# Hybrid layer: delta-rule recurrence, three-branch attention and gated feed-forward

A Trainium2 kernel in Tile, and a series of changes to it. Each change is traced through the code, then its result is given.

The kernel normalises 512 tokens, projects them with matmuls whose operands are split into high and low fp32r parts (`mm3`), and runs a list of jobs that prepare a chunked recurrence and the attention queries and keys. The recurrence goes over four 128-token steps: `stage_a(t)` builds the local matrices, and `stage_b(t - 1)` follows it in the code and carries the state `M` over 64-token chunks. Attention adds a compressed branch to two causal branches per query tile, and `accumulate` then holds eight PSUM banks for `w_out` and later for `w_down`. PE writes PSUM, ACT and DVE read it out, POOL does elementwise work in SBUF, and the sync queue issues the loads and stores. All SBUF and PSUM tiles come from tagged slots; the scheduler derives the waits from who reads and writes each tile.

## The inputs

The reference program's inputs, by name, type and shape:

~~~text
x: float32 [1, 512, 1024]
positions: int32 [1, 512]
norm_mix: float32 [1, 1024]
w_in: float32 [1, 1024, 3128]
mu_shift: float32 [1, 1824]
w0: float32 [1, 512]
w2: float32 [1, 64, 512]
a0: float32 [1, 512]
a2: float32 [1, 64, 512]
g2: float32 [1, 160, 512]
k_k: float32 [1, 512]
k_a: float32 [1, 512]
r_k: float32 [1, 8, 64]
lnx_w: float32 [1, 512]
lnx_b: float32 [1, 512]
pe_k: float32 [1, 32, 64]
wk1: float32 [1, 2048, 256]
bk1: float32 [1, 256]
wk2: float32 [1, 256, 64]
pe_v: float32 [1, 32, 64]
wv1: float32 [1, 2048, 256]
bv1: float32 [1, 256]
wv2: float32 [1, 256, 64]
w_out: float32 [1, 1024, 1024]
norm_ffn: float32 [1, 1024]
w_gate: float32 [1, 1024, 2816]
w_up: float32 [1, 1024, 2816]
w_down: float32 [1, 2816, 1024]
norm_final: float32 [1024]
~~~

## The kernel

This version passes the check below.

~~~python
import math
from contextlib import ExitStack
import concourse.bass as bass
import concourse.tile as tile
from concourse import mybir
from concourse._compat import with_exitstack
F32 = mybir.dt.float32
F32R = mybir.dt.float32r
BF16 = mybir.dt.bfloat16
I32 = mybir.dt.int32
AF = mybir.ActivationFunctionType
OP = mybir.AluOpType
AX = mybir.AxisListType
PSUM = bass.MemoryType.PSUM
S, D = 512, 1024
NT, KB = S // 128, D // 128
RW, NW = 512, 512
RCOLS, INC = 1824, 3128
DFF = 2816
HD = 64
NCH = S // 64
EPS, LNX_EPS = 1e-6, 64e-5
MASK = -1e30
DECAY = math.exp(-0.5)
INV_FREQ = [1.0, 0.1939227432012558, 0.03760603070259094, 0.007292664609849453, 0.0014142135623842478,
            0.00027424818836152554, 5.3182957344688475e-05, 1.0313385246263351e-05]
TWO_PI = 6.283185
def turn_parts(n, bits=12):
    from fractions import Fraction
    pi = Fraction(314159265358979323846264338327950288419716939937510582097494459, 10 ** 62)
    rest, parts, unit = 1 / (2 * pi), [], Fraction(1, 2 ** 14)
    for _ in range(n):
        q = int(rest / unit)
        parts.append(float(q * unit))
        rest -= q * unit
        unit /= 2 ** bits
    return parts
@with_exitstack
def hybrid_layer(ctx: ExitStack, tc: tile.TileContext, x, positions, norm_mix, w_in, mu_shift, w0, w2, a0, a2,
                 g2, k_k, k_a, r_k, lnx_w, lnx_b, pe_k, wk1, bk1, wk2, pe_v, wv1, bv1, wv2, w_out, norm_ffn,
                 w_gate, w_up, w_down, norm_final, out):
    nc = tc.nc
    PE, DVE, ACT, POOL = nc.tensor, nc.vector, nc.scalar, nc.gpsimd
    sb = ctx.enter_context(tc.tile_pool(name="sb", bufs=1))
    pp = ctx.enter_context(tc.tile_pool(name="pp", bufs=1, space=PSUM))
    PS_BUFS = {"mm": 3, "b": 1, "s": 2, "pt": 1, "o": 1}
    def ps(tag, shape=(128, 512), dtype=F32):
        return pp.tile(list(shape), dtype, name="ps_" + tag, tag=tag, bufs=PS_BUFS[tag])
    SB_BUFS = {"L": 4, "b8": 6, "t4": 3, "t2": 3, "wraw": 2, "whi": 2, "wlo": 2}
    def st(shape, tag, bufs=1, dtype=F32):
        return sb.tile(list(shape), dtype, name=tag, tag=tag, bufs=SB_BUFS.get(tag, bufs))
    xf = x.rearrange("b s d -> (b s) d")
    of = out.rearrange("b s d -> (b s) d")
    w_in, w_out, w_gate, w_up, w_down = (w.rearrange("l a b -> (l a) b") for w in (w_in, w_out, w_gate, w_up, w_down))
    def bcast_row(v):
        return bass.AP(tensor=v.tensor, offset=v.offset, ap=[[0, 128], [1, D]])
    def load(src, n):
        b = src.shape[0] // 128
        raw = st([128, 2048], "wraw")[:, 0:b * n].rearrange("p (k n) -> p k n", n=n)
        nc.sync.dma_start(raw, src.rearrange("(k p) n -> p k n", p=128))
        return raw
    kvw = RCOLS + NW
    ident = st([128, 128], "ident")
    POOL.memset(ident, 1.0)
    POOL.affine_select(ident, ident, pattern=[[1, 128]], compare_op=OP.is_equal, fill=0.0, base=0, channel_multiplier=-1)
    eps_t = st([128, 2], "eps")
    POOL.memset(eps_t[:, 0:1], EPS)
    POOL.memset(eps_t[:, 1:2], LNX_EPS)
    xt = st([128, NT, D], "L")
    gain = st([128, D], "t4")
    nc.sync.dma_start(xt[:, 0], xf[0:128])
    nc.sync.dma_start(gain, bcast_row(norm_mix))
    raw0 = load(w_in[:, kvw:kvw + 256], 256)
    for t in range(1, NT):
        nc.sync.dma_start(xt[:, t], xf[t * 128:(t + 1) * 128])
    raw1 = load(w_in[:, 1536:1792], 256)
    def split(src, hi, lo):
        ACT.activation(hi, src, AF.Copy)
        DVE.tensor_sub(lo, src, hi.bitcast(F32))
    def parts(raw):
        b, n = raw.shape[1:]
        hi = st([128, 2048], "whi", 2, F32R)
        lo = st([128, 2048], "wlo", 2, F32R)
        v = [t[:, 0:b * n].rearrange("p (k n) -> p k n", n=n) for t in (hi, lo)]
        with tc.high_priority():
            for k in range(0, b, max(b // 2, 1)):
                e = k + max(b // 2, 1)
                split(raw[:, k:e], v[0][:, k:e], v[1][:, k:e])
        return v
    def weights(src, n):
        return parts(load(src, n))
    def mm3(o, lh, ll, rh, rl, start, stop):
        PE.matmul(o, lh, rh, start=start, stop=False)
        PE.matmul(o, lh, rl, start=False, stop=False)
        PE.matmul(o, ll, rh, start=False, stop=stop)
    def rstd_of(src, tag):
        junk = st([128, D], "t2", dtype=BF16)
        ss = st([128, 3], tag + "ss", 4)
        ACT.activation(junk, src, AF.Square, accum_out=ss[:, 0:1])
        ACT.activation(ss[:, 1:2], ss[:, 0:1], AF.Sqrt, scale=1.0 / D, bias=eps_t[:, 0:1])
        DVE.reciprocal(ss[:, 2:3], ss[:, 1:2])
        return ss[:, 2:3]
    def norm_transposed(src, gain, hT, lT):
        xn2 = st([128, 2, D], "b8")
        for t in range(NT):
            s = src(t)
            r = rstd_of(s, "n")
            xn = xn2[:, t % 2]
            DVE.scalar_tensor_tensor(xn, s, r, gain, op0=OP.mult, op1=OP.mult)
            for k0 in range(0, KB, 4):
                p = ps("s")
                for k in range(4):
                    PE.transpose(p[:, k * 128:(k + 1) * 128], xn[:, (k0 + k) * 128:(k0 + k + 1) * 128], ident)
                pv = p.rearrange("p (k n) -> p k n", n=128)
                sl = slice(t * 128, (t + 1) * 128)
                split(pv, hT[:, k0:k0 + 4, sl], lT[:, k0:k0 + 4, sl])
            yield
    xh = st([128, KB, S], "L", dtype=F32R)
    xl = st([128, KB, S], "L", dtype=F32R)
    nt = norm_transposed(lambda t: xt[:, t], gain, xh, xl)
    next(nt)
    w0p = parts(raw0)
    for _ in nt:
        pass
    scr = st([128, 520], "t2")
    rows, per, posf4 = scr[0:64, 0:128], scr[0:32, 128:256], scr[0:4, 256:384]
    posi = scr[0:4, 384:512].bitcast(I32)
    POOL.memset(rows, 0.0)
    row0 = {}
    at = 0
    for name, v, n in (("mu", mu_shift, 14), ("w0", w0, 4), ("a0", a0, 4), ("k_k", k_k, 4), ("k_a", k_a, 4),
                       ("r_k", r_k, 4), ("lnx_w", lnx_w, 4), ("lnx_b", lnx_b, 4), ("bk1", bk1, 2), ("bv1", bv1, 2)):
        row0[name] = at
        nc.sync.dma_start(rows[at:at + n, :], bass.AP(tensor=v.tensor, offset=v.offset, ap=[[128, n], [1, 128]]))
        at += n
        if name == "mu":
            nc.sync.dma_start(rows[at:at + 1, 0:32], bass.AP(tensor=v.tensor, offset=v.offset + 1792, ap=[[32, 1], [1, 32]]))
            at += 1
    nc.sync.dma_start(posi, positions.rearrange("b (t p) -> (b t) p", p=128))
    posci = st([64, 1], "posci", dtype=I32)
    POOL.memset(posci, 0)
    for g in range(2):
        nc.sync.dma_start(posci[g * 32:g * 32 + 31], bass.AP(tensor=positions.tensor, offset=positions.offset + 31,
                                                               ap=[[16, 31], [1, 1]]))
    identb = st([128, 128], "identb", dtype=BF16)
    DVE.tensor_copy(identb, ident)
    ident2 = st([128, 64], "ident2")
    DVE.tensor_add(ident2, ident[:, 0:64], ident[:, 64:128])
    ones2 = st([128, 128], "ones2")
    POOL.memset(ones2, 0.0)
    POOL.memset(ones2[0:64, 0:64], 1.0)
    POOL.memset(ones2[64:128, 64:128], 1.0)
    negb = st([128, 128], "negb", dtype=BF16)
    POOL.memset(negb, 0.0)
    POOL.affine_select(negb, negb, pattern=[[-1, 128]], compare_op=OP.is_ge, fill=MASK, base=0, channel_multiplier=1)
    amask = st([128, 2, 64], "amask")
    POOL.memset(amask, 1.0)
    for c in range(2):
        h = amask[c * 64:(c + 1) * 64]
        POOL.affine_select(h[:, 0], h[:, 0], pattern=[[1, 64]], compare_op=OP.is_gt, fill=0.0, base=0, channel_multiplier=-1)
        POOL.affine_select(h[:, 1], h[:, 1], pattern=[[1, 64]], compare_op=OP.is_ge, fill=0.0, base=0, channel_multiplier=-1)
    smask = st([128, S], "smask")
    POOL.memset(smask, 1.0)
    POOL.memset(smask.rearrange("p (c t) -> p c t", t=64)[:, :, 0], 0.0)
    cvalid = st([128, NT, 32], "cvalid")
    POOL.memset(cvalid, 1.0)
    POOL.affine_select(cvalid, cvalid, pattern=[[128, NT], [-16, 32]], compare_op=OP.is_ge, fill=0.0, base=-31, channel_multiplier=1)
    POOL.memset(cvalid[:, :, 31], 0.0)
    cneg = st([128, NT, 32], "cneg")
    DVE.tensor_scalar(cneg, cvalid, -MASK, MASK, op0=OP.mult, op1=OP.add)
    epair = st([128, 2, 64], "epair")
    POOL.memset(epair, 1.0)
    for p in range(2):
        POOL.affine_select(epair[:, p], epair[:, p], pattern=[[-2, 64]], compare_op=OP.is_equal, fill=0.0, base=-p, channel_multiplier=1)
    lora = st([128, RW], "lora")
    nc.sync.dma_start(lora[0:64], w2.rearrange("l a b -> (l a) b"))
    nc.sync.dma_start(lora[64:128], a2.rearrange("l a b -> (l a) b"))
    g2m = g2.rearrange("l a b -> (l a) b")
    g2a = st([128, RW], "g2a")
    g2b = st([32, RW], "g2b")
    nc.sync.dma_start(g2a, g2m[0:128])
    nc.sync.dma_start(g2b, g2m[128:160])
    wc2 = st([128, 2, 2, 64], "wc2")
    for a, w in enumerate((wk2, wv2)):
        nc.sync.dma_start(wc2[:, a], w.rearrange("l (u p) d -> p (l u) d", p=128))
    pet = st([128, 2, 16], "pet")
    for a, w in enumerate((pe_k, pe_v)):
        nc.sync.dma_start(per[a * 16:(a + 1) * 16], w.rearrange("l (j q) d -> (l j) (q d)", q=2))
    pt = ps("pt")
    PE.transpose(pt[:, 0:64], rows, ident[0:64, 0:64])
    cs = st([128, 64], "cs")
    DVE.tensor_copy(cs, pt[:, 0:64])
    PE.transpose(pt[:, 64:96], per, ident[0:32, 0:32])
    DVE.tensor_copy(pet.rearrange("p a j -> p (a j)"), pt[:, 64:96])
    def col(name, i):
        return cs[:, row0[name] + i:row0[name] + i + 1]
    omu = st([128, 15], "omu")
    DVE.tensor_scalar(omu, cs[:, 0:15], -1.0, 1.0, op0=OP.mult, op1=OP.add)
    oka = st([128, 4], "oka")
    DVE.tensor_scalar(oka, cs[:, row0["k_a"]:row0["k_a"] + 4], -1.0, 1.0, op0=OP.mult, op1=OP.add)
    DVE.tensor_copy(posf4, posi)
    rsc = st([128, 13, 40], "t2")
    rsc = [rsc[:, i].rearrange("p (t f) -> p t f", f=8) for i in range(13)]
    ang = rsc[0]
    pos = st([128, 5], "pos")
    POOL.memset(pos, 0.0)
    PE.transpose(pt[:, 96:100], posf4, ident[0:4, 0:4])
    DVE.tensor_copy(pos[:, 0:4], pt[:, 96:100])
    DVE.tensor_copy(pos[0:64, 4:5], posci)
    invf = st([128, 8], "invf")
    for j, f in enumerate(INV_FREQ):
        POOL.memset(invf[:, j:j + 1], f)
    POOL.tensor_tensor(ang, pos[:, :, None].to_broadcast([128, 5, 8]), invf[:, None, :].to_broadcast([128, 5, 8]), op=OP.mult)
    hi_, lo_, y_, z_, acc, t_ = rsc[1:7]
    POOL.tensor_scalar(y_, ang, 4097.0, None, op0=OP.mult)
    POOL.tensor_sub(z_, y_, ang)
    POOL.tensor_sub(hi_, y_, z_)
    POOL.tensor_sub(lo_, ang, hi_)
    POOL.memset(acc, 0.0)
    def mod(v, magic):
        POOL.tensor_scalar(z_, v, magic, None, op0=OP.add)
        POOL.tensor_scalar(t_, z_, -magic, None, op0=OP.add)
        POOL.tensor_sub(v, v, t_)
    ONE = 1.5 * 2.0 ** 23
    for a in (hi_, lo_):
        for n, p in enumerate(turn_parts(5)):
            POOL.tensor_scalar(y_, a, p, None, op0=OP.mult)
            if n == 0:
                mod(y_, 1.5 * 2.0 ** 35)
            mod(y_, ONE)
            POOL.tensor_add(acc, acc, y_)
    mod(acc, ONE)
    cosf, sp, cp = rsc[7:10]
    POOL.tensor_scalar(cosf, acc, 0.25, None, op0=OP.add)
    mod(cosf, ONE)
    rope = st([128, 2, 5, 16], "rope")
    ACT.activation(sp, acc, AF.Sin, scale=TWO_PI)
    ACT.activation(cp, cosf, AF.Sin, scale=TWO_PI)
    for o in (0, 8):
        POOL.tensor_copy(rope[:, 0, :, o:o + 8], cp)
    POOL.tensor_scalar(rope[:, 1, :, 0:8], sp, -1.0, None, op0=OP.mult)
    POOL.tensor_copy(rope[:, 1, :, 8:16], sp)
    ropeq = st([128, 2, 4, 16], "ropeq")
    POOL.tensor_scalar(ropeq, rope[:, :, 0:4], 0.125, None, op0=OP.mult)
    def proj_tile(w, c0, m=128):
        p = ps("mm")
        for k in range(KB):
            mm3(p[0:m], w[0][:, k, c0:c0 + m], w[1][:, k, c0:c0 + m], xh[:, k], xl[:, k], k == 0, k == KB - 1)
        return p
    def proj_tok(w, t):
        n = w[0].shape[2]
        p = ps("mm")
        sl = slice(t * 128, (t + 1) * 128)
        for k in range(KB):
            mm3(p[:, 0:n], xh[:, k, sl], xl[:, k, sl], w[0][:, k], w[1][:, k], k == 0, k == KB - 1)
        return p[:, 0:n]
    def mix(p, j, o, m=128):
        tm = st([128, S + 1], "t2")
        POOL.memset(tm[0:m, 0:1], 0.0)
        ACT.activation(tm[0:m, 1:S + 1], p[0:m], AF.Copy, scale=cs[0:m, j:j + 1])
        DVE.scalar_tensor_tensor(o, p[0:m], omu[0:m, j:j + 1], tm[0:m, 0:S], op0=OP.mult, op1=OP.add)
    def rotate(o, src, tab, n, scale=1.0):
        m = src.shape[0]
        ACT.activation(o[:, :, 16:64], src[:, :, 16:64], AF.Copy, scale=scale)
        ta = st([128, 8, 16], "rot", 2)[0:m, 0:n]
        tb = st([128, 8, 16], "rot", 2)[0:m, 0:n]
        cosv, sinv = tab
        DVE.tensor_mul(ta, src[:, :, 0:16], cosv[:, None, :].to_broadcast([m, n, 16]))
        for a in (0, 8):
            DVE.tensor_mul(tb[:, :, a:a + 8], src[:, :, 8 - a:16 - a], sinv[:, None, a:a + 8].to_broadcast([m, n, 8]))
        POOL.tensor_add(o[:, :, 0:16], ta, tb)
    def ch(v):
        return v.rearrange("p (c t) -> p c t", t=64)
    T = {}
    def job_cmp(w):
        ctok = st([128, NT, 4, 64], "t4")
        for t in range(NT):
            ACT.activation(ctok[:, t].rearrange("p h d -> p (h d)"), proj_tok(w, t), AF.Copy)
        xk = st([128, 2, 2, 256], "t4")
        for a in range(2):
            p = ps("s", (128, 2, 256))
            for t in range(NT):
                for g in range(2):
                    for q in range(2):
                        PE.matmul(p[q * 64:q * 64 + 64, g, t * 64:t * 64 + 64], ctok[:, t, a * 2 + g], epair[:, q], start=True, stop=True)
            ACT.activation(xk[:, a], p, AF.Copy)
        T["xk"] = xk
    def job_lat(w):
        wa = st([128, S], "t2")
        mix(proj_tile(w, 0), 12, wa)
        gl = st([128, S], "gl")
        mix(proj_tile(w, 128), 13, gl)
        ACT.activation(wa[0:64], wa[0:64], AF.Tanh)
        sig = st([128, 4, S], "b8")
        ah = st([128, 4, S], "b8")
        for i in range(4):
            for o, b, q in ((sig, "w0", 0), (ah, "a0", 64)):
                p = ps("s")
                PE.matmul(p, lora[q:q + 64, i * 128:(i + 1) * 128], wa[q:q + 64], start=True, stop=True)
                ACT.activation(o[:, i], p, AF.Sigmoid, bias=col(b, i))
        ACT.activation(gl, gl, AF.Sigmoid)
        for i in range(4):
            DVE.tensor_tensor_scan(sig[:, i], smask, sig[:, i], 0.0, OP.mult, OP.add)
        T.update(cum=sig, ah=ah, gl=gl)
    def job_tail(w):
        p = proj_tile(w, 0, 56)
        gt = st([56, S], "gt")
        mix(p, 14, gt[0:32], 32)
        ACT.activation(gt[0:32], gt[0:32], AF.Sigmoid)
        ACT.activation(gt[32:56], p[32:56], AF.Sigmoid)
        gates = st([128, NT, 24], "gates")
        p = ps("pt")
        for t in range(NT):
            PE.transpose(p[:, t * 64:t * 64 + 56], gt[:, t * 128:(t + 1) * 128], ident[0:56, 0:56])
        DVE.tensor_copy(gates, p[:, 0:256].rearrange("p (t c) -> p t c", c=64)[:, :, 32:56])
        T.update(gt=gt, gates=gates)
        ep = st([128, 4, NCH, 65], "b8")
        POOL.memset(ep[:, :, :, 0], 1.0)
        em = st([128, 4, S], "b8")
        for i in range(4):
            ACT.activation(ep[:, i, :, 1:65], ch(T["cum"][:, i]), AF.Exp, scale=-DECAY)
            ACT.activation(em[:, i], T["cum"][:, i], AF.Exp, scale=DECAY)
        dend = st([128, 4, NCH], "dend")
        DVE.tensor_copy(dend, ep[:, :, :, 64])
        T.update(ep=ep, em=em, dend=dend)
    def head_rows(src, i, tag):
        p = ps(tag, (128, NT, 2))
        for t in range(NT):
            PE.matmul(p[:, t], src[:, t * 128:t * 128 + 128], ones2[:, 0:128:64], start=True, stop=True)
        return p
    def job_k(half):
        def f(w):
            if half == 0:
                T["rar"] = st([128, 4, 2, S], "L")
                T["tb"] = st([128, 2, 4, S], "L")
                T["rk"] = st([128, 4, S], "b8")
                T["rb"] = st([128, 4, S], "b8")
            ep, em, ah = T["ep"], T["em"], T["ah"]
            for j in range(2):
                i = half * 2 + j
                kx, sq, kn, tk = (T["tb"][:, i % 2, n] for n in range(4))
                mix(proj_tile(w, j * 128), 4 + i, kx)
                ACT.activation(sq, kx, AF.Square, scale=col("k_k", i))
                p = head_rows(sq, i, "s")
                rn = st([128, NT, 2], "rn", 2)
                DVE.tensor_scalar(rn, p, 1e-24, None, op0=OP.max)
                ACT.activation(rn, rn, AF.Sqrt)
                DVE.reciprocal(rn, rn)
                rx = sq.rearrange("p (t q d) -> p t q d", t=NT, q=2)
                ACT.activation(rx, rn[:, :, :, None].to_broadcast([128, NT, 2, 64]), AF.Copy)
                p = ps("s")
                for t in range(NT):
                    PE.transpose(p[:, t * 128:t * 128 + 128], rx[:, t].rearrange("p q d -> p (q d)"), ident)
                DVE.scalar_tensor_tensor(kn, kx, col("k_k", i), p, op0=OP.mult, op1=OP.mult)
                DVE.tensor_mul(ch(T["rar"][:, i, 0]), ch(kn), ep[:, i, :, 0:64])
                bt = sq
                DVE.scalar_tensor_tensor(bt, kn, -1.0, ah[:, i], op0=OP.mult, op1=OP.mult)
                DVE.tensor_mul(T["rb"][:, i], bt, em[:, i])
                POOL.tensor_scalar(tk, ah[:, i], col("k_a", i), oka[:, i:i + 1], op0=OP.mult, op1=OP.add)
                POOL.tensor_mul(tk, tk, kx)
                POOL.tensor_mul(T["rk"][:, i], tk, em[:, i])
        return f
    def job_r(half):
        def f(w):
            for j in range(2):
                i = half * 2 + j
                rx = st([128, S], "t2")
                mix(proj_tile(w, j * 128), i, rx)
                DVE.tensor_mul(ch(T["rar"][:, i, 1]), ch(rx), T["ep"][:, i, :, 1:65])
            if half == 1:
                solve()
        return f
    def solve():
        rar, rb = T["rar"], T["rb"]
        abc = st([128, NT, 8, 2, 64], "L")
        for t in range(NT):
            for par in range(2):
                p = ps("s", (128, 4, 128))
                q = slice(par * 64, par * 64 + 64)
                for i in range(4):
                    for c in range(2):
                        s0 = t * 128 + c * 64
                        PE.matmul(p[c * 64:c * 64 + 64, i], rb[q, i, s0:s0 + 64], rar[q, i, :, s0:s0 + 64], start=True, stop=True)
                DVE.tensor_mul(abc[:, t].rearrange("p (i q) a s -> p i q (a s)", q=2)[:, :, par], p,
                               amask.rearrange("p a s -> p (a s)")[:, None, :].to_broadcast([128, 4, 128]))
        blk = st([128, 32, 32], "t4")
        for q in range(4):
            nc.sync.dma_start(dblk[32 * q:32 * q + 32].rearrange("m s t -> s m t"),
                              abc[32 * q:32 * q + 32].rearrange("p t h a s -> p (t h) a s")[:, :, 0, 32 * (q % 2):32 * (q % 2) + 32])
        nc.sync.dma_start(blk, dblk)
        inv = st([128, 32, 32], "t4")
        POOL.memset(inv, 0.0)
        invd = inv.rearrange("p a b -> p (a b)")
        POOL.memset(bass.AP(tensor=invd.tensor, offset=invd.offset, ap=[list(invd.ap[0]), [33, 32]]), 1.0)
        tsol = st([128, 256], "t2")
        for s in range(31):
            n = 31 - s
            tv = tsol[:, 0:(s + 1) * n].rearrange("p (a b) -> p a b", b=n)
            DVE.tensor_mul(tv, inv[:, 0:s + 1, s:s + 1].to_broadcast([128, s + 1, n]),
                           blk[:, s:s + 1, s + 1:32].to_broadcast([128, s + 1, n]))
            DVE.tensor_add(inv[:, 0:s + 1, s + 1:32], inv[:, 0:s + 1, s + 1:32], tv)
        nc.sync.dma_start(dinv, inv)
        for i in range(4):
            POOL.tensor_mul(ch(rb[:, i]), ch(rb[:, i]), T["dend"][:, i, :, None].to_broadcast([128, NCH, 64]))
        T["abc"] = abc
    def job_v(half):
        def f(w):
            if half == 0:
                T["rv"] = st([128, 4, S], "b8")
            for j in range(2):
                i = half * 2 + j
                mix(proj_tile(w, j * 128), 8 + i, T["rv"][:, i])
        return f
    def job_kv(b):
        def f(w):
            if b == 0:
                T["kA"] = st([128, 2, 2, S], "b8", dtype=F32R)
                T["kB"] = st([128, 2, S], "kB", dtype=F32R)
                vp = st([128, 2, 1024], "b8")
                T["vtok"] = vp[:, 0].rearrange("p (t b g d) -> p t b g d", t=NT, b=2, g=2)
                T["pg"] = vp[:, 1].rearrange("p (c a i d) -> p c a i d", c=2, a=2, i=4)
            for t in range(NT):
                tl = slice(t * 128, t * 128 + 128)
                p = proj_tok(w, t).rearrange("p (h d) -> p h d", d=64)
                kt = st([128, 2, 64], "kt", 2)
                for o, h0 in ((kt, 0), (T["vtok"][:, t, b], 2)):
                    rotate(o, p[:, h0:h0 + 2], (rope[:, 0, t], rope[:, 1, t]), 2)
                k2 = st([128, 3, 2, 64], "t2", dtype=F32R)
                for a in range(2):
                    ACT.activation(k2[:, 0:2, a], kt, AF.Copy)
                DVE.tensor_sub(k2[:, 2], kt, k2[:, 0:2, 0].bitcast(F32))
                p = ps("s", (128, 4, 128))
                for h in range(3):
                    PE.transpose(p[:, h], k2[:, h].rearrange("p a d -> p (a d)").bitcast(F32), ident)
                ACT.activation(T["kA"][:, b, :, tl], p[:, 0:2], AF.Copy)
                ACT.activation(T["kB"][:, b, tl], p[:, 2], AF.Copy)
        return f
    def job_q(half):
        def f(w):
            if half == 0:
                T["qtok"] = st([128, NT, 8, 64], "b8")
            for t in range(NT):
                p = proj_tok(w, t).rearrange("p (h d) -> p h d", d=64)
                rotate(T["qtok"][:, t, half * 4:half * 4 + 4], p, (ropeq[:, 0, t], ropeq[:, 1, t]), 4, 0.125)
        return f
    dr = ctx.enter_context(tc.tile_pool(name="dr", bufs=1, space=bass.MemoryType.DRAM))
    dblk = dr.tile([128, 32, 32], F32, name="dblk")
    dinv = dr.tile([128, 32, 32], F32, name="dinv")
    def cols(c0, n=256):
        return lambda: load(w_in[:, c0:c0 + n], n)
    def load_tail():
        raw = st([128, 2048], "wraw")[:, 0:448].rearrange("p (k n) -> p k n", n=56)
        nc.sync.dma_start(raw[:, :, 0:32], w_in[:, 1792:1824].rearrange("(k p) n -> p k n", p=128))
        nc.sync.dma_start(raw[:, :, 32:56], w_in[:, 3104:3128].rearrange("(k p) n -> p k n", p=128))
        return raw
    jobs = [(None, job_cmp), (None, job_lat), (load_tail, job_tail),
            (cols(512), job_k(0)), (cols(768), job_k(1)), (cols(0), job_r(0)), (cols(256), job_r(1)),
            (cols(1024), job_v(0)), (cols(1280), job_v(1)),
            (cols(kvw + 256), job_kv(0)), (cols(kvw + 512), job_kv(1)), (cols(RCOLS), job_q(0)), (cols(RCOLS + 256), job_q(1))]
    raws = [raw1]
    w = w0p
    for n, (_, f) in enumerate(jobs):
        if n + 2 < len(jobs):
            raws.append(jobs[n + 2][0]())
        wn = parts(raws.pop(0)) if n + 1 < len(jobs) else None
        f(w)
        w = wn
    xk = T["xk"]
    hidT = st([128, 2, 2, 64], "hidT")
    for a, (w1, b1) in enumerate(((wk1, "bk1"), (wv1, "bv1"))):
        win = st([128, 16, 2, 32], "t4")
        POOL.memset(win[:, :, :, 31], 0.0)
        for j in range(16):
            DVE.tensor_scalar(win[:, j, :, 0:31], xk[:, a, :, j:j + 241:8], pet[:, a, j:j + 1], None, op0=OP.add)
        w1m = w1.rearrange("l a b -> (l a) b")
        ph = [ps("s"), ps("s")]
        for half in range(2):
            w1r = load(w1m[half * 1024:half * 1024 + 1024], 256)
            for u in range(2):
                for j in range(8):
                    jj = half * 8 + j
                    PE.matmul(ph[u][:, 0:64], w1r[:, j, u * 128:u * 128 + 128],
                              win[:, jj].rearrange("p g n -> p (g n)"), start=jj == 0, stop=jj == 15)
        for u in range(2):
            sg = st([128, 64], "rot", 2)
            ACT.activation(sg, ph[u][:, 0:64], AF.Sigmoid, bias=col(b1, u))
            DVE.scalar_tensor_tensor(hidT[:, a, u], ph[u][:, 0:64], col(b1, u), sg, op0=OP.add, op1=OP.mult)
    p = ps("s")
    for u in range(2):
        PE.matmul(p[0:64, 0:64], hidT[:, 0, u], wc2[:, 0, u], start=u == 0, stop=u == 1)
    kct = st([64, 1, 64], "t2")
    rotate(kct, p[0:64, 0:64].rearrange("p (h d) -> p h d", h=1), (rope[0:64, 0, 4], rope[0:64, 1, 4]), 1)
    vcb = st([128, 2, 4, 64], "lora")
    POOL.memset(vcb, 0.0)
    for g in range(2):
        p = ps("s")
        rep = st([128, 2, 4, 32], "t2")
        ACT.activation(rep, hidT[:, 1, :, None, g * 32:g * 32 + 32].to_broadcast([128, 2, 4, 32]), AF.Copy)
        for u in range(2):
            PE.matmul(p[:, 0:64], rep[:, u].rearrange("p a n -> p (a n)"), wc2[:, 1, u], start=u == 0, stop=u == 1)
        for h in range(4):
            DVE.tensor_copy(vcb[h * 32:h * 32 + 32, g, h], p[h * 32:h * 32 + 32, 0:64])
    rar, abc, rb, rk_, rv, dend, gl, gt = (T[n] for n in ("rar", "abc", "rb", "rk", "rv", "dend", "gl", "gt"))
    akd = st([128, 8, 2, 128], "whi")
    rbx = st([128, 2, 8, 128], "whi")
    ybz = st([128, 2, 8, 128], "wlo")
    ybd, az = ybz[:, 0], ybz[:, 1]
    P = az
    qt2 = st([128, 2048], "wlo")
    Q = qt2[:, 0:1024].rearrange("p (h n) -> p h n", h=8)
    sk, rh0 = (qt2[:, 1024 + 512 * i:1536 + 512 * i].rearrange("p (i s) -> p i s", i=4) for i in range(2))
    wuv = st([128, 2048], "wraw")
    WU = wuv[:, 0:1024].rearrange("p (h n) -> p h n", h=8)
    vt, bt = (wuv[:, 1024 + 512 * i:1536 + 512 * i].rearrange("p (h n) -> p h n", h=8) for i in range(2))
    krys = st([128, 4, 512], "wraw")
    kt = krys[:, 0].rearrange("p (h n) -> p h n", h=8)
    tmpA, tmpB, rh1 = (krys[:, i].rearrange("p (i s) -> p i s", i=4) for i in (1, 2, 3))
    rhs = rh0, rh1
    mst = st([128, 2, 4, 64], "smask")
    for z in (akd, rbx, ybd):
        POOL.memset(z, 0.0)
    rbd, b12 = rbx[:, 0], rbx[:, 1]
    yrn = st([128, 2, 4, S], "L")
    yr, yn = yrn[:, 0], yrn[:, 1]
    pgt = [[[T["pg"][:, c, a] for c in range(2)] for a in range(2)],
           [[yn[:, :, 256 + a * 128 + c * 64:320 + a * 128 + c * 64] for c in range(2)] for a in range(2)]]
    def stage_a(t):
        tl = slice(t * 128, t * 128 + 128)
        for q in range(4):
            nc.sync.dma_start(ybd[32 * q:32 * q + 32, :, 32 * q:32 * q + 32],
                              dinv[32 * q + t * 8:32 * q + t * 8 + 8].rearrange("h r s -> r h s"))
        for c in range(2):
            cr = slice(c * 64, c * 64 + 64)
            ACT.activation(rbd[cr, :, cr], abc[cr, t, :, 1], AF.Copy)
            ACT.activation(b12[c * 64:c * 64 + 32, :, c * 64 + 32:c * 64 + 64], abc[c * 64:c * 64 + 32, t, :, 0, 32:64], AF.Copy)
        for par in range(2):
            p = ps("mm", (128, 4, 128))
            q = slice(par * 64, par * 64 + 64)
            for i in range(4):
                for c in range(2):
                    s0 = t * 128 + c * 64
                    PE.matmul(p[c * 64:c * 64 + 64, i], rk_[q, i, s0:s0 + 64], rar[q, i, :, s0:s0 + 64], start=True, stop=True)
            for c in range(2):
                cr = slice(c * 64, c * 64 + 64)
                DVE.tensor_mul(akd.rearrange("p (i q) a s -> p i q a s", q=2)[cr, :, par, :, cr], p[cr].rearrange("p i (a s) -> p i a s", a=2),
                               amask[cr, None].to_broadcast([64, 4, 2, 64]))
        dv = dend[:, :, 2 * t:2 * t + 2, None].to_broadcast([128, 4, 2, 64])
        DVE.tensor_mul(sk.rearrange("p i (c s) -> p i c s", c=2), rk_[:, :, tl].rearrange("p i (c s) -> p i c s", c=2), dv)
        for src, o in ((rar[:, :, 0, tl], az[:, :, 0:64]), (rv[:, :, tl], vt), (rb[:, :, tl], bt), (sk, kt)):
            p = ps("mm", (128, 4, 128))
            for i in range(4):
                PE.transpose(p[:, i], src[:, i], ident)
            pv = p.rearrange("p i (q d) -> p (i q) d", q=2)
            if o is vt:
                vs = st([128, 8], "vs", 2)
                DVE.tensor_reduce(vs, pv, axis=AX.X, op=OP.add)
                DVE.scalar_tensor_tensor(o, vs[:, :, None].to_broadcast([128, 8, 64]), -1.0 / 64, pv, op0=OP.mult, op1=OP.add)
            else:
                ACT.activation(o, pv, AF.Copy)
        p = ps("mm", (128, 8, 64))
        for h in range(8):
            PE.matmul(p[:, h], akd[:, h, 0], vt[:, h], start=True, stop=True)
        ACT.activation(az[:, :, 64:128], p, AF.Copy)
        for l, r, o in ((ybd, az, Q), (b12, Q, P), (ybd, P, WU)):
            for h0 in (0, 4):
                p = ps("mm", (128, 4, 128))
                for h in range(4):
                    PE.matmul(p[:, h], l[:, h0 + h], r[:, h0 + h], start=True, stop=True)
                if o is WU:
                    DVE.tensor_add(o[:, h0:h0 + 4], p, Q[:, h0:h0 + 4])
                else:
                    ACT.activation(o[:, h0:h0 + 4], p, AF.Copy)
        p = ps("mm", (128, 4, 128))
        for h in range(8):
            i, q = h // 2, slice((h % 2) * 64, (h % 2) * 64 + 64)
            PE.matmul(p[q, i], WU[:, h, 0:64], rbd[:, h], start=True, stop=True)
        rh = rhs[t % 2]
        DVE.tensor_add(rh, p, rar[:, :, 1, tl])
        p = ps("mm", (128, 4, 128))
        for h in range(8):
            i, q = h // 2, slice((h % 2) * 64, (h % 2) * 64 + 64)
            PE.matmul(p[q, i], vt[:, h], akd[:, h, 1], start=True, stop=False)
            PE.matmul(p[q, i], WU[:, h, 64:128], rbd[:, h], start=False, stop=True)
        ACT.activation(yr[:, :, tl], p, AF.Copy)
        pgs = pgt[t % 2]
        for c in range(2):
            cg = 2 * t + c
            cr = slice(c * 64, c * 64 + 64)
            p = ps("mm", (128, 2, 4, 64))
            for h in range(8):
                i, q = h // 2, slice((h % 2) * 64, (h % 2) * 64 + 64)
                PE.matmul(p[q, 0, i], WU[cr, h, 0:64], bt[cr, h], start=True, stop=True)
                PE.matmul(p[q, 1, i], bt[cr, h], WU[cr, h, 64:128], start=True, stop=False)
                PE.matmul(p[q, 1, i], kt[cr, h], vt[cr, h], start=False, stop=True)
            phi, gam = pgs[0][c], pgs[1][c]
            POOL.tensor_mul(phi, ident2[:, None, :].to_broadcast([128, 4, 64]), dend[:, :, cg:cg + 1].to_broadcast([128, 4, 64]))
            DVE.tensor_add(phi, phi, p[:, 0])
            ACT.activation(gam, p[:, 1], AF.Copy)
        return rh, pgs
    def stage_b(t, rh, pgs, M):
        tl = slice(t * 128, t * 128 + 128)
        ys = yr[:, :, tl]
        for c in range(2):
            cg = 2 * t + c
            cr = slice(c * 64, c * 64 + 64)
            phi, gam = pgs[0][c], pgs[1][c]
            if M is None:
                M = mst[:, 0]
                ACT.activation(M, gam, AF.Copy)
                continue
            Mn = mst[:, cg % 2]
            for par in range(2):
                q = slice(par * 64, par * 64 + 64)
                pm = ps("b", (128, 4, 64))
                for i in range(4):
                    PE.matmul(pm[q, i], phi[q, i], M[q, i], start=True, stop=True)
                DVE.tensor_add(Mn[q], pm[q], gam[q])
            for par in range(2):
                q = slice(par * 64, par * 64 + 64)
                py = ps("b", (128, 4, 64))
                for i in range(4):
                    PE.matmul(py[q, i], M[q, i], rh[q, i, cr], start=True, stop=True)
                DVE.tensor_add(ys[q, :, cr], py[q], ys[q, :, cr])
            M = Mn
        ACT.activation(tmpA, ys, AF.Square)
        p = ps("b", (128, 4, 2))
        for i in range(4):
            PE.matmul(p[:, i], tmpA[:, i], ones2[:, 0:128:64], start=True, stop=True)
        rn = st([128, NT, 2], "rn", 2)
        ACT.activation(rn, p, AF.Sqrt, scale=1.0 / 64, bias=eps_t[:, 1:2])
        DVE.reciprocal(rn, rn)
        p = ps("b", (128, 4, 128))
        ACT.activation(tmpA.rearrange("p i (q d) -> p i q d", q=2), rn[:, :, :, None].to_broadcast([128, NT, 2, 64]), AF.Copy)
        for i in range(4):
            PE.transpose(p[:, i], tmpA[:, i], ident)
        yc = ys
        DVE.tensor_mul(yc, ys, p)
        for i in range(4):
            DVE.scalar_tensor_tensor(tmpB[:, i], rar[:, i, 1, tl], col("r_k", i), rk_[:, i, tl], op0=OP.mult, op1=OP.mult)
        p = ps("b", (128, 4, 128))
        PE.matmul(p, ones2, tmpB, start=True, stop=True)
        DVE.tensor_mul(tmpB, p, rv[:, :, tl])
        def cb(name):
            return cs[:, row0[name]:row0[name] + 4, None].to_broadcast([128, 4, 128])
        DVE.tensor_mul(yc, yc, cb("lnx_w"))
        POOL.tensor_add(tmpB, tmpB, cb("lnx_b"))
        DVE.tensor_add(yc, yc, tmpB)
        p = ps("b", (128, 4, 128))
        for i in range(4):
            PE.matmul(p[:, i], g2a[:, i * 128:i * 128 + 128], gl[:, tl], start=True, stop=False)
            PE.matmul(p[:, i], g2b[:, i * 128:i * 128 + 128], gt[0:32, tl], start=False, stop=True)
        DVE.tensor_mul(yc, yc, p)
        return M
    M = None
    prev = None
    for t in range(NT):
        cur = stage_a(t)
        if prev is not None:
            M = stage_b(t - 1, *prev, M)
        prev = cur
    stage_b(NT - 1, *prev, M)
    qtok, vtok, gates, kA, kB = (T[n] for n in ("qtok", "vtok", "gates", "kA", "kB"))
    qT = st([128, 8, S], "L", dtype=F32R)
    kcA = st([128, 2, 64], "kcA", dtype=F32R)
    kc2 = st([64, 4, 64], "t2", dtype=F32R)
    for a in range(2):
        ACT.activation(kc2[:, a], kct[:, 0], AF.Copy)
    for a in range(2):
        DVE.tensor_sub(kc2[:, 2 + a], kct[:, 0], kc2[:, 0].bitcast(F32))
    p = ps("s")
    for a in range(2):
        PE.transpose(p[:, a * 64:a * 64 + 64], kc2[:, 2 * a:2 * a + 2].rearrange("p a d -> p (a d)").bitcast(F32), ident[0:64, 0:64])
    kcA0 = st([128, 64], "invf")
    POOL.memset(kcA0, 0.0)
    ACT.activation(kcA[:, 0], p[:, 0:64], AF.Copy)
    DVE.tensor_copy(kcA[:, 1], kcA0)
    for g in range(2):
        gs = slice(g * 64, g * 64 + 64)
        ACT.activation(kcA[gs, 1, g * 32:g * 32 + 32], p[gs, 64 + g * 32:96 + g * 32], AF.Copy)
    for t in range(NT):
        q2 = st([128, 8, 2, 64], "t4", 1, F32R)
        for g in range(2):
            hs = slice(g * 4, g * 4 + 4)
            ACT.activation(q2[:, hs, g], qtok[:, t, hs], AF.Copy)
            DVE.tensor_sub(q2[:, hs, 1 - g], qtok[:, t, hs], q2[:, hs, g].bitcast(F32))
            p = ps("s", (128, 4, 128))
            for h in range(4):
                PE.transpose(p[:, h], q2[:, g * 4 + h].rearrange("p a d -> p (a d)").bitcast(F32), ident)
            ACT.activation(qT[:, hs, t * 128:t * 128 + 128], p, AF.Copy)
    for t in range(NT):
        n = (t + 1) * 128
        ql = slice(t * 128, t * 128 + 128)
        gv = gates[:, t].rearrange("p (h b) -> p b h", b=3)
        yt = st([128, 8, 64], "t2")
        for b in range(3):
            den = st([128, 8], "den", 2)
            po = ps("o", (128, 8, 64))
            if b == 0:
                pc = ps("s", (128, 8, 32))
                for h in range(8):
                    g = h // 4
                    for a in range(2):
                        PE.matmul(pc[:, h], qT[:, h, ql], kcA[:, a, g * 32:g * 32 + 32], start=a == 0, stop=a == 1)
                sc = st([128, 8, 32], "t2")
                mx = st([128, 8], "mx", 2)
                DVE.tensor_add(sc, pc, cneg[:, t, None, :].to_broadcast([128, 8, 32]))
                DVE.tensor_reduce(mx, sc, axis=AX.X, op=OP.max)
                DVE.tensor_sub(sc, sc, mx[:, :, None].to_broadcast([128, 8, 32]))
                ACT.activation(sc, sc, AF.Exp)
                DVE.tensor_reduce(den, sc, axis=AX.X, op=OP.add)
                POOL.tensor_mul(sc, sc, cvalid[:, t, None, :].to_broadcast([128, 8, 32]))
                p = ps("pt", (128, 2, 128))
                for g in range(2):
                    PE.transpose(p[:, g], sc[:, g * 4:g * 4 + 4].rearrange("p h n -> p (h n)"), ident)
                pcT = st([128, 2, 128], "t2")
                ACT.activation(pcT, p, AF.Copy)
                for g in range(2):
                    PE.matmul(po[:, g * 4:g * 4 + 4], pcT[:, g], vcb[:, g].rearrange("p h d -> p (h d)"), start=True, stop=True)
            else:
                for h in range(8):
                    g = h // 4
                    pS = ps("s")
                    gs = slice(g * 64, g * 64 + 64)
                    PE.matmul(pS[:, 0:n], qT[:, h, ql], kA[:, b - 1, g, 0:n], start=True, stop=False)
                    PE.matmul(pS[:, 0:n], qT[gs, h, ql], kB[gs, b - 1, 0:n], start=False, stop=False)
                    PE.matmul(pS[:, t * 128:n], identb, negb, start=False, stop=True)
                    m = st([128, 1], "m", 8)
                    DVE.tensor_reduce(m, pS[:, 0:n], axis=AX.X, op=OP.max, negate=True)
                    prt = st([128, 2, S], "t4")
                    pr, pTs = prt[:, 0], prt[:, 1]
                    ACT.activation(pr[:, 0:n], pS[:, 0:n], AF.Exp, bias=m, accum_out=den[:, h:h + 1])
                    pT = ps("pt")
                    for j in range(t + 1):
                        PE.transpose(pT[:, j * 128:j * 128 + 128], pr[:, j * 128:j * 128 + 128], ident)
                    if h % 2:
                        DVE.tensor_copy(pTs[:, 0:n], pT[:, 0:n])
                    else:
                        ACT.activation(pTs[:, 0:n], pT[:, 0:n], AF.Copy)
                    for j in range(t + 1):
                        PE.matmul(po[:, h], pTs[:, j * 128:j * 128 + 128], vtok[:, j, b - 1, g], start=j == 0, stop=j == t)
            coef = st([128, 8], "coef", 2)
            DVE.reciprocal(coef, den)
            DVE.tensor_mul(coef, coef, gv[:, b])
            cv = coef[:, :, None].to_broadcast([128, 8, 64])
            if b == 0:
                DVE.tensor_mul(yt, po, cv)
            else:
                y2 = st([128, 8, 64], "t2")
                DVE.tensor_mul(y2, po, cv)
                POOL.tensor_add(yt, yt, y2)
        p = ps("pt", (128, 4, 128))
        for k in range(4):
            PE.transpose(p[:, k], yt[:, 2 * k:2 * k + 2].rearrange("p h d -> p (h d)"), ident)
        ACT.activation(yn[:, :, ql], p, AF.Copy)
    x2 = st([128, NT, D], "L")
    nc.sync.dma_start(x2, xf.rearrange("(t p) d -> p t d", p=128))
    gain2 = st([128, D], "t4")
    nc.sync.dma_start(gain2, bcast_row(norm_ffn))
    ORDER = ["s", "s", "pt", "o", "b", "mm", "mm", "mm"]
    def accumulate(hi, lo, w, blocks):
        banks = [ps(o) for o in ORDER]
        for k0 in range(0, blocks, 2):
            wh, wl = weights(w[k0 * 128:k0 * 128 + 256], D)
            for t in range(NT):
                for f in range(2):
                    for k in range(2):
                        a, b = hi(k0 + k, t), lo(k0 + k, t)
                        mm3(banks[t * 2 + f], a, b, wh[:, k, f * 512:f * 512 + 512], wl[:, k, f * 512:f * 512 + 512],
                            k0 + k == 0, k0 + k == blocks - 1)
        return banks
    def jit(src):
        ring = st([128, 4, 2, S], "L", dtype=F32R)
        done = {}
        def part(j):
            def f(k, t):
                if k not in done:
                    done[k] = ring[:, k % 4]
                    split(src(k), done[k][:, 0], done[k][:, 1])
                return done[k][:, j, t * 128:t * 128 + 128]
            return f
        return part(0), part(1)
    banks = accumulate(*jit(lambda k: (yr if k < 4 else yn)[:, k % 4]), w_out, 8)
    for t in range(NT):
        for f in range(2):
            sl = slice(f * 512, f * 512 + 512)
            DVE.tensor_add(x2[:, t, sl], banks[t * 2 + f], x2[:, t, sl])
    fh = st([128, KB, S], "L", dtype=F32R)
    fl = st([128, KB, S], "L", dtype=F32R)
    for _ in norm_transposed(lambda t: x2[:, t], gain2, fh, fl):
        pass
    NF = DFF // 128
    hid = []
    for f in range(0, NF, 4):
        h4 = st([128, 4, S], "b8")
        hid += [h4[:, i] for i in range(4)]
    for f0 in range(0, NF, 2):
        pg = []
        gw = weights(w_gate[:, f0 * 128:f0 * 128 + 256], 256)
        uw = weights(w_up[:, f0 * 128:f0 * 128 + 256], 256)
        for j in range(2):
            pr_ = []
            for (wh, wl), tag in ((gw, "mm"), (uw, "o")):
                p = ps(tag)
                for k in range(KB):
                    mm3(p, wh[:, k, j * 128:j * 128 + 128], wl[:, k, j * 128:j * 128 + 128], fh[:, k], fl[:, k], k == 0, k == KB - 1)
                pr_.append(p)
            sg = st([128, S], "t2")
            ACT.activation(sg, pr_[0], AF.Silu)
            DVE.tensor_mul(hid[f0 + j], sg, pr_[1])
    banks = accumulate(*jit(lambda k: hid[k]), w_down, NF)
    gain3 = st([128, D], "t4")
    nc.sync.dma_start(gain3, bcast_row(norm_final))
    o2 = st([128, 2, D], "b8")
    for t in range(NT):
        for f in range(2):
            sl = slice(f * 512, f * 512 + 512)
            DVE.tensor_add(x2[:, t, sl], banks[t * 2 + f], x2[:, t, sl])
        r = rstd_of(x2[:, t], "f")
        o = o2[:, t % 2]
        DVE.scalar_tensor_tensor(o, x2[:, t], r, gain3, op0=OP.mult, op1=OP.mult)
        nc.sync.dma_start(of[t * 128:(t + 1) * 128], o)
_INS = ['x', 'positions', 'norm_mix', 'w_in', 'mu_shift', 'w0', 'w2', 'a0', 'a2', 'g2', 'k_k', 'k_a', 'r_k', 'lnx_w',
        'lnx_b', 'pe_k', 'wk1', 'bk1', 'wk2', 'pe_v', 'wv1', 'bv1', 'wv2', 'w_out', 'norm_ffn', 'w_gate', 'w_up',
        'w_down', 'norm_final']
def kernel(**inputs):
    import numpy as _np
    import concourse.bacc as _bacc
    import concourse.tile as _tile
    from concourse import mybir as _mybir
    from concourse.bass_utils import run_bass_kernel_spmd as _run
    nc = _bacc.Bacc("TRN2", target_bir_lowering=False, num_devices=1)
    arrays, args = {}, []
    for name in _INS:
        a = _np.ascontiguousarray(inputs[name])
        arrays[f"in_{name}_dram"] = a
        args.append(nc.dram_tensor(f"in_{name}_dram", a.shape, _mybir.dt.from_np(a.dtype), kind="ExternalInput").ap())
    args.append(nc.dram_tensor("out_0_dram", (1, S, D), F32, kind="ExternalOutput").ap())
    with _tile.TileContext(nc, schedule_with_timeline_sim=True) as tc:
        hybrid_layer(tc, *args)
    r = _run(nc, [arrays], core_ids=[0])
    return r.results[0]["out_0_dram"]
~~~

## The check

Each version is built for the chip and then run in the instruction-level simulator with its race detector on. The run must end, and the outputs must be finite and agree with the reference within bounds. A version can fail by a data race (a PSUM bank conflict among them), a semaphore race, a deadlock, NaN or inf, wrong values, a read of memory that it has not written, or a refusal by the build. The simulator fills memory that was never written with NaN and refuses most reads of bytes that still belong to an earlier tile. Tile gives a tile its slot at its first write; tiles of one tag take their slots in the order in which the code first writes them, while other ready work may be reordered; a deadlock over slots is found when the kernel is built.

## Change 1, to the kernel above

~~~diff
--- before.py
+++ after.py
@@ -633,11 +633,11 @@
         ACT.activation(tmpA.rearrange("p i (q d) -> p i q d", q=2), rn[:, :, :, None].to_broadcast([128, NT, 2, 64]), AF.Copy)
         for i in range(4):
             PE.transpose(p[:, i], tmpA[:, i], ident)
-        yc = ys
+        yc = yr[:, :, tl]
         DVE.tensor_mul(yc, ys, p)
         for i in range(4):
             DVE.scalar_tensor_tensor(tmpB[:, i], rar[:, i, 1, tl], col("r_k", i), rk_[:, i, tl], op0=OP.mult, op1=OP.mult)
-        p = ps("b", (128, 4, 128))
+        p = ps("mm", (128, 4, 128))
         PE.matmul(p, ones2, tmpB, start=True, stop=True)
         DVE.tensor_mul(tmpB, p, rv[:, :, tl])
         def cb(name):
@@ -670,13 +670,7 @@
     p = ps("s")
     for a in range(2):
         PE.transpose(p[:, a * 64:a * 64 + 64], kc2[:, 2 * a:2 * a + 2].rearrange("p a d -> p (a d)").bitcast(F32), ident[0:64, 0:64])
-    kcA0 = st([128, 64], "invf")
-    POOL.memset(kcA0, 0.0)
-    ACT.activation(kcA[:, 0], p[:, 0:64], AF.Copy)
-    DVE.tensor_copy(kcA[:, 1], kcA0)
-    for g in range(2):
-        gs = slice(g * 64, g * 64 + 64)
-        ACT.activation(kcA[gs, 1, g * 32:g * 32 + 32], p[gs, 64 + g * 32:96 + g * 32], AF.Copy)
+    ACT.activation(kcA, p[:, 0:128].rearrange("p (a n) -> p a n", a=2), AF.Copy)
     for t in range(NT):
         q2 = st([128, 8, 2, 64], "t4", 1, F32R)
         for g in range(2):
@@ -699,8 +693,9 @@
                 pc = ps("s", (128, 8, 32))
                 for h in range(8):
                     g = h // 4
-                    for a in range(2):
-                        PE.matmul(pc[:, h], qT[:, h, ql], kcA[:, a, g * 32:g * 32 + 32], start=a == 0, stop=a == 1)
+                    gs = slice(g * 64, g * 64 + 64)
+                    PE.matmul(pc[:, h], qT[:, h, ql], kcA[:, 0, g * 32:g * 32 + 32], start=True, stop=False)
+                    PE.matmul(pc[:, h], qT[gs, h, ql], kcA[gs, 1, g * 32:g * 32 + 32], start=False, stop=True)
                 sc = st([128, 8, 32], "t2")
                 mx = st([128, 8], "mx", 2)
                 DVE.tensor_add(sc, pc, cneg[:, t, None, :].to_broadcast([128, 8, 32]))
~~~

The change writes `yc` as `yr[:, :, tl]`, takes the bank for the `ones2`/`tmpB` product from "mm", fills `kcA` with one copy, and contracts the second compressed-score matmul over `gs` rows. Two things are to be checked: whether the "mm" tiles of `stage_a` and `stage_b` can take and release slots in code order, and whether `qT[gs]` and `kcA[gs, 1]` pair query high parts with key low parts.

`PS_BUFS` gives "mm" three slots. In code order, each "mm" tile of `stage_a` is read out by DVE or ACT before the next one is first written. The moved tile of `stage_b` is written by `PE.matmul(p, ones2, tmpB, start=True, stop=True)` and read by the `DVE.tensor_mul` after it. A waiting tile waits only for earlier code, so the slots hold.

`q2[:, hs, g]` is the high part, and its transpose lands in rows `gs` of `qT`. Columns 64 to 127 of `p` are key low parts in both row halves. The pairing holds.

`pc` is 8 × 32 fp32, one bank. In their second matmul, heads 0 to 3 write it with a stationary operand of 64 rows at partition 0, heads 4 to 7 with one at partition 64. From `h` = 3 to `h` = 4 only another PE matmul stands between two such writes, and no wait. The Trainium skill's page "PSUM — Partial Sum Buffer" says that different row tiles of one tiling mode writing one bank and quadrant collide at four or more columns. These write 32, so they race.

Verdict: it fails with a data race.

Result: the version failed with a data race.

~~~text
PsumBankConflict: PSUM bank conflict (core 0): PE WRITE(ps_s_3300) and the earlier PE WRITE(ps_s_3300) both use PSUM bank 0, partitions 0-31, and nothing orders them: the earlier instruction is PE instruction #1786 and engine PE is only synchronized with PE instructions through #1776. PSUM collision: two Tensor Engine matmuls from different row tiles (stationary operands at SBUF partitions 0 and 64, tiling mode 64x128) write the same PSUM bank quadrant (partitions 0-127 and 0-127) without ordering. The PE array runs different row tiles of one tiling mode concurrently; on trn2 this is NRT error 1004 (PSUM_COLLISION) at 4 or more fp32 columns per matmul and silently wrong sums at 1-2 columns. Order the two with a semaphore wait, or put them on different banks. (neuron-cc's scheduler fences such pairs, in a pass concourse does not run; Tile serializes the accesses to each PSUM bank.)
[cut]
~~~

## Change 2, to the kernel above

~~~diff
--- before.py
+++ after.py
@@ -756,7 +756,7 @@
     nc.sync.dma_start(x2, xf.rearrange("(t p) d -> p t d", p=128))
     gain2 = st([128, D], "t4")
     nc.sync.dma_start(gain2, bcast_row(norm_ffn))
-    ORDER = ["s", "s", "pt", "o", "b", "mm", "mm", "mm"]
+    ORDER = ["s", "s", "pt", "pt", "o", "mm", "mm", "mm"]
     def accumulate(hi, lo, w, blocks):
         banks = [ps(o) for o in ORDER]
         for k0 in range(0, blocks, 2):
@@ -769,14 +769,13 @@
                             k0 + k == 0, k0 + k == blocks - 1)
         return banks
     def jit(src):
-        ring = st([128, 4, 2, S], "L", dtype=F32R)
         done = {}
         def part(j):
             def f(k, t):
                 if k not in done:
-                    done[k] = ring[:, k % 4]
-                    split(src(k), done[k][:, 0], done[k][:, 1])
-                return done[k][:, j, t * 128:t * 128 + 128]
+                    done[k] = (st([128, S], "t2", dtype=F32R), st([128, S], "t2", dtype=F32R))
+                    split(src(k), *done[k])
+                return done[k][j][:, t * 128:t * 128 + 128]
             return f
         return part(0), part(1)
     banks = accumulate(*jit(lambda k: (yr if k < 4 else yn)[:, k % 4]), w_out, 8)
~~~

The change replaces the "b" entry of `ORDER` with a second "pt", and lets `jit` take two "t2" tiles per block instead of slices of an "L" ring. Two things are to be checked: whether tag "pt" has a slot for each of its tiles that `accumulate` holds at once, and whether tag "t2" has slots for all the split tiles that one pair of blocks keeps in use.

`PS_BUFS` gives "pt" one slot, and `ORDER` names "pt" for both `banks[2]` and `banks[3]`. Each of them takes matmuls from all eight blocks of `w_out` and is read by `DVE.tensor_add` only after `accumulate` returns. So `banks[3]` can be first written only when `banks[2]` has had all its matmuls and its read.

Tag "t2" has three slots, and blocks 0 and 1 need four tiles, a high and a low each. Block 0's two tiles and block 1's high tile fill the tag, and block 1's low tile waits. Each of the three holders is read by matmuls into all eight banks, `banks[3]` among them.

The circle closes. Block 0's matmuls into `banks[3]` need the slot of `banks[2]`; `banks[2]` needs block 1's low tile; that tile needs a "t2" slot; and the holders wait for the matmuls into `banks[3]`. The weights are caught too: "whi" has two slots, and the tile for `k0` = 4 needs the one for `k0` = 0, which the same matmuls must still read. The build deadlocks.

Verdict: it deadlocks.

Result: the version deadlocked.

~~~text
DeadlockException: Deadlock detected!
Tile whi_4648 (needed by I-4650, InstActivation from kernel.py::78) is waiting for a slot of tag 'whi' (without tag= or offset=, a tile's tag is its name) of pool 'sb' (bufs=2); all of that tag's slots are held by whi_4520, whi_4584.
Tile wraw_4871 (needed by I-4872, InstDMACopy from kernel.py::60) is waiting for a slot of tag 'wraw' (without tag= or offset=, a tile's tag is its name) of pool 'sb' (bufs=2); all of that tag's slots are held by wraw_4646, wraw_4710.
Tile t2_4534 (needed by I-4536, InstTensorTensor from kernel.py::79) is waiting for a slot of tag 't2' (without tag= or offset=, a tile's tag is its name) of pool 'sb' (bufs=3); all of that tag's slots are held by t2_4526, t2_4527, t2_4533.
[cut]
~~~

## Change 3, to the kernel above

~~~diff
--- before.py
+++ after.py
@@ -515,15 +515,13 @@
     krys = st([128, 4, 512], "wraw")
     kt = krys[:, 0].rearrange("p (h n) -> p h n", h=8)
     tmpA, tmpB, rh1 = (krys[:, i].rearrange("p (i s) -> p i s", i=4) for i in (1, 2, 3))
-    rhs = rh0, rh1
+    rhs, pgt = (rh0, rh1), (T["pg"], st([128, 2, 2, 4, 64], "pg"))
     mst = st([128, 2, 4, 64], "smask")
     for z in (akd, rbx, ybd):
         POOL.memset(z, 0.0)
     rbd, b12 = rbx[:, 0], rbx[:, 1]
     yrn = st([128, 2, 4, S], "L")
     yr, yn = yrn[:, 0], yrn[:, 1]
-    pgt = [[[T["pg"][:, c, a] for c in range(2)] for a in range(2)],
-           [[yn[:, :, 256 + a * 128 + c * 64:320 + a * 128 + c * 64] for c in range(2)] for a in range(2)]]
     def stage_a(t):
         tl = slice(t * 128, t * 128 + 128)
         for q in range(4):
@@ -592,7 +590,7 @@
                 PE.matmul(p[q, 0, i], WU[cr, h, 0:64], bt[cr, h], start=True, stop=True)
                 PE.matmul(p[q, 1, i], bt[cr, h], WU[cr, h, 64:128], start=True, stop=False)
                 PE.matmul(p[q, 1, i], kt[cr, h], vt[cr, h], start=False, stop=True)
-            phi, gam = pgs[0][c], pgs[1][c]
+            phi, gam = pgs[:, c, 0], pgs[:, c, 1]
             POOL.tensor_mul(phi, ident2[:, None, :].to_broadcast([128, 4, 64]), dend[:, :, cg:cg + 1].to_broadcast([128, 4, 64]))
             DVE.tensor_add(phi, phi, p[:, 0])
             ACT.activation(gam, p[:, 1], AF.Copy)
@@ -603,7 +601,7 @@
         for c in range(2):
             cg = 2 * t + c
             cr = slice(c * 64, c * 64 + 64)
-            phi, gam = pgs[0][c], pgs[1][c]
+            phi, gam = pgs[:, c, 0], pgs[:, c, 1]
             if M is None:
                 M = mst[:, 0]
                 ACT.activation(M, gam, AF.Copy)
@@ -670,13 +668,7 @@
     p = ps("s")
     for a in range(2):
         PE.transpose(p[:, a * 64:a * 64 + 64], kc2[:, 2 * a:2 * a + 2].rearrange("p a d -> p (a d)").bitcast(F32), ident[0:64, 0:64])
-    kcA0 = st([128, 64], "invf")
-    POOL.memset(kcA0, 0.0)
-    ACT.activation(kcA[:, 0], p[:, 0:64], AF.Copy)
-    DVE.tensor_copy(kcA[:, 1], kcA0)
-    for g in range(2):
-        gs = slice(g * 64, g * 64 + 64)
-        ACT.activation(kcA[gs, 1, g * 32:g * 32 + 32], p[gs, 64 + g * 32:96 + g * 32], AF.Copy)
+    ACT.activation(kcA, p[:, 0:128].rearrange("p (a n) -> p a n", a=2), AF.Copy)
     for t in range(NT):
         q2 = st([128, 8, 2, 64], "t4", 1, F32R)
         for g in range(2):
@@ -699,8 +691,9 @@
                 pc = ps("s", (128, 8, 32))
                 for h in range(8):
                     g = h // 4
-                    for a in range(2):
-                        PE.matmul(pc[:, h], qT[:, h, ql], kcA[:, a, g * 32:g * 32 + 32], start=a == 0, stop=a == 1)
+                    gs = slice(g * 64, g * 64 + 64)
+                    PE.matmul(pc[:, h], qT[:, h, ql], kcA[:, 0, g * 32:g * 32 + 32], start=True, stop=False)
+                    PE.matmul(pc[:, h], qT[gs, h, ql], kcA[gs, 1, g * 32:g * 32 + 32], start=False, stop=True)
                 sc = st([128, 8, 32], "t2")
                 mx = st([128, 8], "mx", 2)
                 DVE.tensor_add(sc, pc, cneg[:, t, None, :].to_broadcast([128, 8, 32]))
~~~

The change gives odd steps' `phi` and `gam` a tile of their own, "pg", in place of part of `yn`, fills `kcA` with one copy, and restricts the second compressed-score matmul to `gs` rows. Two things are to be checked: whether SBUF has room for "pg" beside every other tag, and whether `qT[gs]` and `kcA[gs, 1]` pair query high parts with key low parts.

Per partition, "L" takes 4 × 16,384 bytes, "b8" 6 × 8,320 (its largest tile is `ep`, 4 × 8 × 65 fp32), "t4" 3 × 4,096, "t2" 3 × 2,080, and "wraw", "whi" and "wlo" 6 × 8,192: together 183,136. The other tags, from `ident` to `coef`, add 27,936 with each tile rounded up to 32 bytes, "invf" now being 32. That makes 211,072 bytes.

"pg" is 2 × 2 × 4 × 64 fp32, 4,096 bytes more: 215,168, or 210.125 KiB. The Trainium skill's page "SBUF — State Buffer" gives about 208 KiB usable on trn2, 212,992 bytes. By that figure about 1,900 bytes are free without "pg", so the pool cannot be placed.

Rows `gs` of `qT` hold the transpose of `q2[:, hs, g]`, the high part, and `kcA[gs, 1]` holds key low parts, so the pairing is right. Those matmuls carry a second fault: heads 0 to 3 and 4 to 7 write the one bank of `pc` from different row tiles with no wait. That is met only when instructions run, and allocation refuses the kernel first.

Verdict: the build refuses it.

Result: the version was refused by the build.

~~~text
ValueError: Not enough space for pool "sb" with 210.125 kb per partition, max_allocated=0 in MemoryType.SB. There was 207.8740234375 kb per partition left
  Pool allocated at kernel.py:44
  line 832, in kernel: hybrid_layer(tc, *args)
~~~

## Change 4, to the kernel above

~~~diff
--- before.py
+++ after.py
@@ -699,8 +699,9 @@
                 pc = ps("s", (128, 8, 32))
                 for h in range(8):
                     g = h // 4
-                    for a in range(2):
-                        PE.matmul(pc[:, h], qT[:, h, ql], kcA[:, a, g * 32:g * 32 + 32], start=a == 0, stop=a == 1)
+                    gs = slice(g * 64, g * 64 + 64)
+                    PE.matmul(pc[:, h], qT[:, h, ql], kcA[:, 0, g * 32:g * 32 + 32], start=True, stop=False)
+                    PE.matmul(pc[:, h], qT[gs, h, ql], kcA[gs, 1, g * 32:g * 32 + 32], start=False, stop=True)
                 sc = st([128, 8, 32], "t2")
                 mx = st([128, 8], "mx", 2)
                 DVE.tensor_add(sc, pc, cneg[:, t, None, :].to_broadcast([128, 8, 32]))
@@ -769,14 +770,13 @@
                             k0 + k == 0, k0 + k == blocks - 1)
         return banks
     def jit(src):
-        ring = st([128, 4, 2, S], "L", dtype=F32R)
         done = {}
         def part(j):
             def f(k, t):
                 if k not in done:
-                    done[k] = ring[:, k % 4]
-                    split(src(k), done[k][:, 0], done[k][:, 1])
-                return done[k][:, j, t * 128:t * 128 + 128]
+                    done[k] = (st([128, S], "t2", dtype=F32R), st([128, S], "t2", dtype=F32R))
+                    split(src(k), *done[k])
+                return done[k][j][:, t * 128:t * 128 + 128]
             return f
         return part(0), part(1)
     banks = accumulate(*jit(lambda k: (yr if k < 4 else yn)[:, k % 4]), w_out, 8)
~~~

The change contracts the second compressed-score matmul over the `gs` rows only, and lets `jit` take two "t2" tiles per block instead of slices of an "L" ring. Two things are to be checked: whether the `gs` rows of `kcA[:, 1]` carry every low-part product that `pc` needs, and whether tag "t2" has slots for all the split tiles that one pair of blocks in `accumulate` keeps in use.

`DVE.tensor_copy(kcA[:, 1], kcA0)` zeroes plane 1, and the `ACT.activation` for each `g` writes low parts only in rows `gs`, columns `g * 32` to `g * 32 + 31`. A head of group `g` reads just those columns, so the other 64 rows added zeros. Every low-part product is kept.

A pair of blocks takes four "t2" tiles against three slots. The 24 matmuls of the even block go to eight banks, each with a slot of its own under `ORDER` and `PS_BUFS`, and read nothing of the odd block. They can run while the odd block's low tile waits, and then free two slots. No circle forms.

`pc` is 1,024 bytes per partition, one bank. Its second matmuls use 64 stationary rows, at partition 0 for heads 0 to 3 and at partition 64 for heads 4 to 7, each writing 32 columns on 128 partitions. Between those of `h` = 3 and `h` = 4 stands a PE matmul but no wait. By the Trainium skill's page "PSUM — Partial Sum Buffer", such row tiles collide in one bank. This is a data race.

Verdict: it fails with a data race.

Result: the version failed with a data race.

~~~text
PsumBankConflict: PSUM bank conflict (core 0): PE WRITE(ps_s_3305) and the earlier PE WRITE(ps_s_3305) both use PSUM bank 0, partitions 0-31, and nothing orders them: the earlier instruction is PE instruction #1781 and engine PE is only synchronized with PE instructions through #1709. PSUM collision: two Tensor Engine matmuls from different row tiles (stationary operands at SBUF partitions 0 and 64, tiling mode 64x128) write the same PSUM bank quadrant (partitions 0-127 and 0-127) without ordering. The PE array runs different row tiles of one tiling mode concurrently; on trn2 this is NRT error 1004 (PSUM_COLLISION) at 4 or more fp32 columns per matmul and silently wrong sums at 1-2 columns. Order the two with a semaphore wait, or put them on different banks. (neuron-cc's scheduler fences such pairs, in a pass concourse does not run; Tile serializes the accesses to each PSUM bank.)
[cut]
~~~

## Change 5, to the kernel above

~~~diff
--- before.py
+++ after.py
@@ -629,15 +629,15 @@
         rn = st([128, NT, 2], "rn", 2)
         ACT.activation(rn, p, AF.Sqrt, scale=1.0 / 64, bias=eps_t[:, 1:2])
         DVE.reciprocal(rn, rn)
-        p = ps("b", (128, 4, 128))
+        p = ps("mm", (128, 4, 128))
         ACT.activation(tmpA.rearrange("p i (q d) -> p i q d", q=2), rn[:, :, :, None].to_broadcast([128, NT, 2, 64]), AF.Copy)
         for i in range(4):
             PE.transpose(p[:, i], tmpA[:, i], ident)
-        yc = ys
+        yc = yr[:, :, tl]
         DVE.tensor_mul(yc, ys, p)
         for i in range(4):
             DVE.scalar_tensor_tensor(tmpB[:, i], rar[:, i, 1, tl], col("r_k", i), rk_[:, i, tl], op0=OP.mult, op1=OP.mult)
-        p = ps("b", (128, 4, 128))
+        p = ps("mm", (128, 4, 128))
         PE.matmul(p, ones2, tmpB, start=True, stop=True)
         DVE.tensor_mul(tmpB, p, rv[:, :, tl])
         def cb(name):
~~~

The change moves two PSUM tiles of `stage_b`, the one for the transposed `tmpA` and the one for the `ones2`/`tmpB` product, from "b" to "mm", and writes `yc` as `yr[:, :, tl]`. Two things are to be checked: whether the "mm" tiles of `stage_a` and `stage_b` can take and release slots in code order, and whether `yc` names the same elements as `ys`.

"mm" has three slots. One `stage_a` writes 17 "mm" tiles, each read out by DVE or ACT, in code order, before the next one's first write. `stage_b` now adds two. The first is written by `PE.transpose(p[:, i], tmpA[:, i], ident)` and read by `DVE.tensor_mul(yc, ys, p)`; the second is written by the `ones2` matmul and read by `DVE.tensor_mul(tmpB, p, rv[:, :, tl])`.

The code runs `stage_a(t)`, then `stage_b(t - 1)`, then `stage_a(t + 1)`. The two tiles need `tmpA`, `tmpB` and the "b" tiles before them, all made from earlier code, and nothing in them waits for `stage_a(t + 1)`. A tile that waits for a slot therefore waits only for readers that the code issues before it, and no circle forms. Each tile is 4 × 128 fp32, 2 KiB, one bank as before, and both products contract over all 128 rows.

`ys = yr[:, :, tl]` with the same `tl`, so `yc` names the same 4 × 128 elements. The in-place products still update the `yr` that `jit` reads later.

Verdict: it passes the check.

Result: the version passed the check.

## Change 6, to the kernel above

~~~diff
--- before.py
+++ after.py
@@ -670,13 +670,7 @@
     p = ps("s")
     for a in range(2):
         PE.transpose(p[:, a * 64:a * 64 + 64], kc2[:, 2 * a:2 * a + 2].rearrange("p a d -> p (a d)").bitcast(F32), ident[0:64, 0:64])
-    kcA0 = st([128, 64], "invf")
-    POOL.memset(kcA0, 0.0)
-    ACT.activation(kcA[:, 0], p[:, 0:64], AF.Copy)
-    DVE.tensor_copy(kcA[:, 1], kcA0)
-    for g in range(2):
-        gs = slice(g * 64, g * 64 + 64)
-        ACT.activation(kcA[gs, 1, g * 32:g * 32 + 32], p[gs, 64 + g * 32:96 + g * 32], AF.Copy)
+    ACT.activation(kcA, p[:, 0:128].rearrange("p (a n) -> p a n", a=2), AF.Copy)
     for t in range(NT):
         q2 = st([128, 8, 2, 64], "t4", 1, F32R)
         for g in range(2):
~~~

The change fills both halves of `kcA` with one copy from `p`, in place of a zero fill and per-group copies, and leaves the compressed-score matmuls as they are. Two things are to be checked: whether contracting `qT` with all 128 rows of `kcA[:, 1]` gives scores in `pc` within the bounds, and whether the copy puts each column of `p` where those matmuls read it.

For a head of group `g`, `q2[:, hs, g]` is the query high part and `q2[:, hs, 1 - g]` the low part, so after the transpose rows `gs` of `qT` hold high parts and the other 64 rows low parts. `kc2[:, 0]` and `kc2[:, 1]` are key high parts, `kc2[:, 2]` and `kc2[:, 3]` low parts, so both row halves of `kcA[:, 0]` are high and both of `kcA[:, 1]` low. The two matmuls sum high × high, low × high, high × low and low × low. The last term belongs to the full product of query and key, so the scores gain accuracy.

The two transposes fill columns 0 to 127 of `p` on all 128 partitions. The copy sends column `a * 64 + n` to `kcA[:, a, n]`, and the matmul reads `kcA[:, a, g * 32:g * 32 + 32]`, which is columns `a * 64 + g * 32` onward: the 32 columns of group `g`. Nothing is read unwritten. Both matmuls contract over all 128 rows, so the bank of `pc` sees one row tile.

Verdict: it passes the check.

Result: the version passed the check.
